# A change to a kernel

A Trainium2 kernel in raw Bass. Each change is traced through the code before it is run; then its result is given, and at the end why.

## The inputs

From the reference program:

~~~python
D_MODEL = 1024
BATCH = 1
SEQ = 128
DEPTH = 2
DEC_BATCH = 1
DEC_SEQ = 256
PAST_LEN = 128
GRID_W = 64
EPS = 1e-6
N_MOD = 6
POOL_GROUPS = 4
POOL_WINDOWS = (2, 4, 8, 16)
POOL_DIM = D_MODEL // 2
POOL_GROUP_DIM = POOL_DIM // POOL_GROUPS
ATT_HEADS = 4
ATT_QK_DIM = 64
ATT_V_DIM = 2 * ATT_QK_DIM
ATT_QK_TOTAL = ATT_HEADS * 2 * ATT_QK_DIM
ATT_DIM = ATT_HEADS * ATT_V_DIM
ROPE_BASE = 10000.0
Q_BLOCK = 128
SSD_DIM = D_MODEL // 2
SSD_HEAD_DIM = 64
SSD_HEADS = SSD_DIM // SSD_HEAD_DIM
SSD_GROUPS = 2
SSD_STATE = 128
SSD_CONV_W = 3
SSD_CHUNK = 128
SSD_XBC_DIM = SSD_DIM + 2 * SSD_GROUPS * SSD_STATE
MIX_DIM = POOL_DIM + ATT_DIM + SSD_DIM
IN_SIZES = (POOL_DIM, ATT_QK_TOTAL, ATT_QK_TOTAL, ATT_DIM, SSD_DIM, SSD_XBC_DIM, 2 * SSD_HEADS)
IN_DIM = sum(IN_SIZES)
FFN_DIM = ((8 * D_MODEL // 3 + 127) // 128) * 128
FFN_CONV_W = 3
kernel_name = 'hybrid_flow_prefix_trunk'
~~~

The reference program's inputs, by name, type and shape:

~~~text
x_prompt: float32 [1, 128, 1024]
x_sample: float32 [1, 256, 1024]
c: float32 [1, 1024]
cache_attn_k: float32 [1, 2, 128, 4, 2, 64]
cache_attn_v: float32 [1, 2, 128, 4, 128]
state_ssd: float32 [1, 2, 2, 8, 64, 128]
c_ctx: float32 [1024]
w_mod: float32 [2, 1024, 6144]
b_mod: float32 [2, 6144]
norm1_g: float32 [2, 1024]
w_in: float32 [2, 1024, 3600]
pool_w: float32 [2, 4, 128, 128]
pool_scale: float32 [2, 512]
att_lambda: float32 [2, 4, 64]
att_subln_g: float32 [2, 128]
ssd_conv_w: float32 [2, 3, 1024]
ssd_conv_b: float32 [2, 1024]
ssd_dt_bias: float32 [2, 2, 8]
ssd_A_log: float32 [2, 2, 8]
ssd_D: float32 [2, 8]
ssd_norm_g: float32 [2, 512]
w_gate: float32 [2, 1024, 3072]
b_gate: float32 [2, 3072]
w_branch: float32 [2, 1536, 1024]
w_out: float32 [2, 1024, 1024]
norm2_g: float32 [2, 1024]
ffn_w_up: float32 [2, 1024, 5632]
ffn_conv_w: float32 [2, 3, 5632]
ffn_conv_b: float32 [2, 5632]
ffn_w_down: float32 [2, 2816, 1024]
final_norm_g: float32 [1024]
~~~

## The kernel

This version passes the check below. Parts that the changes do not touch are left out, as marked.

~~~python
from contextlib import ExitStack
import numpy as np
import concourse.bass as bass
from concourse import mybir
F32 = mybir.dt.float32
F32R = mybir.dt.float32r
ALU = mybir.AluOpType
ACT = mybir.ActivationFunctionType
AX = mybir.AxisListType
P = 128
D = 1024
KT = D // P
DEPTH = 2
SEQ, LAT, PAST = 128, 256, 128
# ... lines 15 to 17 left out
T = CTX0 + SEQ
SEGS = ((0, LAT), (CTX0, T))
(A0, A1), (B0, B1) = SEGS
# ... lines 21 to 31 left out
FT = FFN // P
NEG = -1e30
TINY = 1e-37
XBC, UU, QQ, KK, VV, ZZ, GATE, BRANCH, OUT, UP, DOWN = (
# ... lines 36 to 41 left out
G_OF = {g: i for i, g in enumerate(GROUPS)}
# ... lines 43 to 46 left out
UNITS = ([(XBC, j, 0) for j in range(8)] + [(UU, j, 0) for j in range(4)] + [(QQ, j, 0) for j in range(4)]
# ... lines 48 to 51 left out
NU = len(UNITS)
U_OF = {u: i for i, u in enumerate(UNITS)}
AHEAD = 3
NRAW, NMOD, NHL = 4, 2, 3
JOINT = 3
# ... lines 57 to 83 left out
BEHIND = (JOINT, UP0 + JOINT, NU + JOINT, NU + UP0 + JOINT)
def joint_place(u):
    return next((u - u0 for u0 in (0, UP0) if u0 <= u < u0 + JOINT), None)
def updates(u):
    kind, _j, part = UNITS[u]
    return kind == OUT or kind == DOWN and part == 2
def closing_unit(g):
    kind, j = GROUPS[g]
# ... lines 92 to 94 left out
def done_after(u):
    kind, j, part = UNITS[u]
# ... lines 97 to 120 left out
MOD_NO = {lu: i for i, lu in enumerate(MODS)}
# ... lines 122 to 134 left out
for _u, (_k, _j, _c) in enumerate(UNITS):
# ... lines 136 to 185 left out
def norm_number(l, nth):
    return 2 * l + nth - 1
def count(l, per, i):
    return l * per + i + 1
class Steps:
    def __init__(self, eng, sem):
        self.eng, self.sem, self.n = eng, sem, 0
# ... lines 193 to 196 left out
def tables():
# ... lines 198 to 221 left out
    for g, w in enumerate(WINDOWS):
# ... lines 223 to 231 left out
def build(nc, wstream, whead, par, bias, tab, xs, xp, cvec, cvec_rows, kc, vc, st0, fng, y, newk, newv, news):
    ctx = ExitStack()
    with ctx:
        def sb(name, shape, dt=F32, where=ctx):
            return where.enter_context(nc.sbuf_tensor(name, shape, dt))
        def sem(name):
            return ctx.enter_context(nc.semaphore(name))
# ... lines 239 to 243 left out
        hh = sb("hh", [P, KT, T], F32R)
# ... lines 245 to 349 left out
        misc = ctx.enter_context(nc.psum_tensor("misc", [P, 512], F32))
        mixes = ctx.enter_context(nc.psum_tensor("mixes", [P, 3, 512], F32))
        mix5 = mixes[:, 0, :]
        mix6 = mixes[:, 1, :]
        mix7 = mixes[:, 2, :]
        dtc = gates[:, 13, :]
        head_bank = [(mix7, mix5)[p % 2][:, 8 * (p // 2):8 * (p // 2) + 8] for p in range(KT // 2)]
        wt_bank = (acc[3], misc[:, :])
        mz = misc[:, 0:T]
        LAST = slice(3 * P, 4 * P)
        def score_banks(t):
            if t < 2:
                return mix5[:, 0:PAST + LAT], mix6[:, 0:PAST + LAT]
            return mix5[:, LAST], mix6[:, LAST]
        def weight_tiles(i, t):
            if t < 2:
                return pr[:, i % 2, 0, :], pr[:, i % 2, 1, :]
            return sqa[:, 0:P], prc[:, :]
        def turned(i):
            a0 = (PAST + LAT) * (i % 2)
            return at_[:, a0:a0 + P * (3 if i % 2 == 0 else 4)]
        def value_bank(t):
            return (mix5, mix7, mix6)[t][:, LAST]
        SUM_BANKS = (misc, mix5)
        row_banks = (rowf, rowb)
        ring = [cv[:, 0, :], cv[:, 1, :], th[:, 0, :], th[:, 1, :]]
        def prm_(name, i=0, n=1):
            at = PAR[name][0] + i
            return prm[:, at:at + n]
        wdt = prm_("wdt", 0, KT * 16).rearrange("p (k c) -> p k c", k=KT)
        def tab_(name):
            at, n = TAB[name]
            return tb[:, at:at + n]
        ident, ones, le, ge = (tab_(n) for n in ("ident", "ones", "le", "ge"))
        tri, neg = (le, ge), (tab_("negf"), tab_("negb"))
        cos, sin = tab_("cos"), tab_("sin")
        edge = tab_("edge").rearrange("p (g s k) -> p g s k", g=4, s=2)
        cs_in = sem("cs_in")
        x_in = sem("x_in")
        tab_in = sem("tab_in")
        ones_in = sem("ones_in")
        rows_made = sem("rows_made")
        part_done = sem("part_done")
        part_in = sem("part_in")
        head_in = [sem(f"head_in{j}") for j in range(KT)]
        head_done = sem("head_done")
        scale_ready = sem("scale_ready")
        affine_done = sem("affine_done")
        fg_in = sem("fg_in")
        par_in = [sem(f"par_in{l}") for l in range(DEPTH)]
        cache_in = sem("cache_in")
        state_in = sem("state_in")
        raw_in = [sem(f"raw_in{i}") for i in range(NRAW)]
        mod_in = [sem(f"mod_in{i}") for i in range(NMOD)]
        hi_done = sem("hi_done")
        hi_left = sem("hi_left")
        joint_left = sem("joint_left")
        lo_done = sem("lo_done")
        pool_lo_done = sem("pool_lo_done")
        unit_used = sem("unit_used")
        branch_half = sem("branch_half")
        mod_used = sem("mod_used")
        crow_in = sem("crow_in")
        crow_tanh = sem("crow_tanh")
        crow_ready = sem("crow_ready")
        cs_ready = sem("cs_ready")
        cs_tanh = sem("cs_tanh")
        cs_half = sem("cs_half")
        wt_done = sem("wt_done")
        wt_in = sem("wt_in")
        misc_done = sem("misc_done")
        z_ss = sem("z_ss")
        zeroed = sem("zeroed")
        sq_done = sem("sq_done")
        sq_sum = sem("sq_sum")
        sq_last = sem("sq_last")
        prescaled = sem("prescaled")
        rs_ready = sem("rs_ready")
        sum_half = sem("sum_half")
        rs_half = sem("rs_half")
# ... lines 430 to 435 stand in the diff
        cv_done = sem("cv_done")
        cv_tanh = sem("cv_tanh")
        cv_out = sem("cv_out")
        par_ready = sem("par_ready")
        lam_exp = sem("lam_exp")
        lam_sum = sem("lam_sum")
        wd_hi = sem("wd_hi")
        u_in = sem("u_in")
        pooled = sem("pooled")
        pads = sem("pads")
        op_done = sem("op_done")
        qk_in = sem("qk_in")
        qk_done = sem("qk_done")
        v_in = sem("v_in")
        z_tanh = sem("z_tanh")
        z_done = sem("z_done")
        dt_in = sem("dt_in")
        dt_raw = sem("dt_raw")
        dt_log = sem("dt_log")
        dt_floor = sem("dt_floor")
        ln_done = sem("ln_done")
        adt_done = sem("adt_done")
        ada_done = sem("ada_done")
        runs_out = sem("runs_out")
        rows_in = [sem(f"rows_in{d}") for d in range(2)]
        sm_done = sem("sm_done")
        ede_done = sem("ede_done")
        wdc_done = sem("wdc_done")
        s_done = sem("s_done")
        nm_done = sem("nm_done")
        exp_done = sem("exp_done")
        a_done = sem("a_done")
        tr_done = sem("tr_done")
        at_done = sem("at_done")
        av_done = sem("av_done")
        o_done = sem("o_done")
        rooted = sem("rooted")
        ot_done = sem("ot_done")
        ors_done = sem("ors_done")
        on_done = sem("on_done")
        xt_done = sem("xt_done")
        xt_in = sem("xt_in")
        xw_done = sem("xw_done")
        cst_done = sem("cst_done")
        st_done = sem("st_done")
        xk_done = sem("xk_done")
        xwe_done = sem("xwe_done")
        ends_done = sem("ends_done")
        ends_kept = sem("ends_kept")
        d_done = sem("d_done")
        e_done = sem("e_done")
        eb_done = sem("eb_done")
        m_done = sem("m_done")
        y_done = sem("y_done")
        yz_done = sem("yz_done")
        zsq_done = sem("zsq_done")
        zsq_sum = sem("zsq_sum")
        zrs_done = sem("zrs_done")
        zn_done = sem("zn_done")
        g_done = sem("g_done")
        gb_done = sem("gb_done")
        mg_done = sem("mg_done")
        k_out = sem("k_out")
        v_out = sem("v_out")
        st_out = sem("st_out")
        y_scaled = sem("y_scaled")
        y_ready = sem("y_ready")
        y_out = sem("y_out")
        dve_step = sem("dve_step")
        act_step = sem("act_step")
        pool_step = sem("pool_step")
        SP_N1, SP_OP, SP_OT, SP_Z, SP_MG, SP_N2, SP_FF = 0, 8, 12, 16, 20, 28, 36
        NSPLIT = SP_FF + FT
        F_N1, F_MG, F_N2, F_FF = 0, 8, 16, 24
        NFULL = F_FF + FT
        def raw_slot(u):
            return u % NRAW
        def raw_value(l, u):
            return 16 * (l * (NU // NRAW) + u // NRAW + 1)
        def wait_lo(eng, n):
# ... lines 516 to 540 left out
        def _(sp):
# ... lines 542 to 551 left out
            for i, (l, kind, u) in enumerate(STREAM):
                if i == JOINT:
# ... lines 554 to 556 left out
                if i == JOINT + 1:
# ... lines 558 to 568 left out
            for i, (j0, j1) in enumerate(Y_PARTS):
# ... lines 570 to 573 left out
        def _(pool):
# ... lines 575 to 603 left out
            def pooling(l, j):
# ... lines 605 to 619 left out
                for (a, b), u0 in zip(SEGS, (ULAT, UCTX)):
                    n = b - a
                    step.then(nc.gpsimd.tensor_scalar(out[:, a:b], win[:, u0:u0 + n], 1.0 / WINDOWS[j], None, ALU.mult))
                    nc.gpsimd.tensor_tensor(out[:, a:a + PADL], win[:, u0:u0 + PADL], edge[:, j, 0, :], ALU.mult)
                    step.then(nc.gpsimd.tensor_tensor(out[:, b - PADL:b], win[:, u0 + n - PADL:u0 + n],
                                                      edge[:, j, 1, :], ALU.mult))
                    ins = nc.gpsimd.tensor_tensor(out[:, a:b], out[:, a:b], ut[:, j, u0:u0 + n], ALU.subtract)
# ... lines 627 to 633 left out
            def load_rows(l, y_):
# ... lines 635 to 641 left out
                for d, bank in enumerate(row_banks):
# ... lines 643 to 647 left out
            for l in range(DEPTH):
# ... lines 649 to 654 left out
                for u in range(NU):
# ... lines 656 to 701 left out
                    if u >= DOWN0 and UNITS[u][2] == 2:
                        if u == DOWN0 + 2:
                            pool.wait_ge(misc_done, count(l, NMISC, M_N2))
                        sum_square(UNITS[u][1], norm_number(l + 1, 0))
# ... lines 706 to 709 left out
        def _(pe):
            mm = nc.tensor.matmul
            def mean_squares(l, i):
                n = norm_number(l, i == M_N2)
                misc_turn(l, i)
                pe.wait_ge(sq_sum, POOLED_SQ * (n + 1))
                for (a0, a1), bank in zip(SEGS, SUM_BANKS):
                    mm(bank[:, a0:a1], ones, sqa[:, a0:a1], start=True, stop=False)
                pe.wait_ge(sq_done, KT + (KT - 1) * (n + 1))
                for (a0, a1), bank in zip(SEGS, SUM_BANKS):
                    mm(bank[:, a0:a1], ones, th[:, (KT - 2) % 2, a0:a1], start=False, stop=False)
                pe.wait_ge(sq_last, 2 * n + 1)
                mm(mz[:, A0:A1], ones, th[:, (KT - 1) % 2, A0:A1], start=False, stop=True).then_inc(sum_half, 1)
                pe.wait_ge(sq_last, 2 * n + 2)
                mm(mix5[:, B0:B1], ones, th[:, (KT - 1) % 2, B0:B1], start=False, stop=True).then_inc(misc_done, 1)
            def fill_gap():
                for _ in range(GAP_PRODUCTS):
                    mm(mix6[:, 0:T], ident, tb[:, 0:T], start=True, stop=True)
            def conditioning_rows():
                for v in range(2):
                    for k in range(KT):
                        last = mm(acc[2 * v + k // 4][:, P * (k % 4):P * (k % 4) + P],
# ... lines 732 to 746 left out
            def shift_products(j):
# ... lines 748 to 751 left out
                for k in range(KT):
                    g = k % 4
                    last = mm(mix6[32 * g:32 * g + 32, P * i:P * i + P], cpad[:, k, :], head[:, 2 * j, P * k:P * k + P],
                              start=(k < 4), stop=(k >= 4))
                return last
            def scale_products(j):
                p = j // 2
                n, at = PE_SCALE.index(j), P * head_slots(p).index(KT + j)
                for k in range(KT):
# ... lines 761 to 763 left out
                    last = mm(mix6[32 * g:32 * g + 32, at:at + P], cpad[:, k, :], wt[:, n % NWT, k, :],
                              start=(k < 4), stop=(k >= 4))
                return last
            def head_sums(p):
                pe.wait_ge(part_in, p + 1)
                for i in range(len(head_slots(p))):
                    last = mm(head_bank[p][:, 2 * i:2 * i + 2], part[:, P * i:P * i + P], tab_("sel")[:, 0:2],
                              start=True, stop=True)
                last.then_inc(head_done, 1)
            def first_joint():
                def weights(i, k):
                    return wh[:, i, P * k:P * k + P], wl[:, i, P * k:P * k + P]
                def high_products(k, i):
                    w1, w2 = weights(i, k)
                    mm(acc[i][:, 0:T], w1, hh[:, k, :], start=(k == 0), stop=False)
                    mm(acc[i][:, 0:T], w2, hh[:, k, :], start=False, stop=False)
                def low_product(k, i):
                    return mm(acc[i][:, 0:T], weights(i, k)[0], hl[:, k, :], start=False, stop=(k == KT - 1))
                def tile(k, between=None):
                    if k == 0:
                        for i in range(JOINT):
                            wait_lo(pe, i)
                    pe.wait_ge(h_hi, count(0, NSPLIT, SP_N1 + k))
                    for i in range(JOINT):
# ... lines 788 to 790 left out
                    pe.wait_ge(h_lo, count(0, NSPLIT, SP_N1 + k))
                    for i in range(JOINT):
# ... lines 793 to 811 left out
                pe.wait_ge(h_hi, count(0, NSPLIT, SP_N1 + k - 1))
                high_products(k - 1, 0)
                pe.wait_ge(h_lo, count(0, NSPLIT, SP_N1 + k - 1))
                low_product(k - 1, 0)
                pe.wait_ge(h_hi, count(0, NSPLIT, SP_N1 + k))
                high_products(k, 0)
                pe.wait_ge(h_lo, count(0, NSPLIT, SP_N1 + k))
                low_product(k, 0).then_inc(unit_used, 1)
                for i in range(1, JOINT):
                    high_products(k - 1, i)
                    low_product(k - 1, i)
                    high_products(k, i)
                    low_product(k, i).then_inc(unit_used, 1)
            def first_squares():
                for j in range(KT):
                    pe.wait_ge(sq_done, j + 1)
                    last = mm(mz, ones, sq0[:, j, :], start=(j == 0), stop=(j == KT - 1))
                last.then_inc(misc_done, 1)
            def misc_turn(l, i):
                if i:
                    misc_read(pe, l, i - 1)
                elif l:
                    misc_read(pe, l - 1, NMISC - 1)
            def three(out, sh, sl, mhi, mlo, start, stop):
                mm(out, sh, mhi, start=start, stop=False)
                mm(out, sh, mlo, start=False, stop=False)
                return mm(out, sl, mhi, start=False, stop=stop)
            def unit(l, u):
                kind, j, part = UNITS[u]
                s = (l * NU + u) % NHL
                wait_lo(pe, l * NU + u)
                def blk(b):
                    return wh[:, s, P * b:P * b + P], wl[:, s, P * b:P * b + P]
                def open_bank(g):
                    if g >= BANKS:
                        group_read(pe, l, g - BANKS)
                    return acc[g % BANKS]
                if kind == VV:
                    for c in range(NCH):
                        g = G_OF[(VV, c)]
                        bank = acc[g % BANKS] if part else open_bank(g)
                        tok = slice(CHUNK0[c], CHUNK0[c] + P)
                        for kk in range(2):
                            k = 2 * part + kk
                            wsl = slice(4 * P * kk, 4 * P * kk + 4 * P)
                            last = three(bank[:, :], hh[:, k, tok], hl[:, k, tok], wh[:, s, wsl], wl[:, s, wsl],
                                         k == 0, k == KT - 1)
                elif kind == BRANCH:
                    b = j // KT
                    src = ((hh, hl, 0), (hh, hl, 4), (osh, osl, 0))[b]
                    for jj in range(2):
                        g = G_OF[(BRANCH, j + jj)]
                        bank = open_bank(g)
                        for k in range(4):
                            if jj == 0 and j % KT == 0:
                                pe.wait_ge(h_lo, count(l, NSPLIT, (SP_OP, SP_OT, SP_Z)[b] + k))
                            w1, w2 = blk(4 * jj + k)
                            last = three(bank[:, 0:T], w1, w2, src[0][:, src[2] + k, :], src[1][:, src[2] + k, :],
                                         k == 0, k == 3)
                        if jj == 0:
                            last.then_inc(branch_half, 1)
                elif kind == DOWN:
                    g = G_OF[(DOWN, j)]
                    k0, k1 = DOWN_CUTS[part]
                    bank = open_bank(g) if part == 0 else acc[g % BANKS]
                    for k in range(k0, k1):
                        if j == 0:
                            pe.wait_ge(h_lo, count(l, NSPLIT, SP_FF + k))
                        w1, w2 = blk(k - k0)
                        last = three(bank[:, 0:T], w1, w2, ah[:, k, :], al[:, k, :], k == 0, k == FT - 1)
                else:
                    g = G_OF[(kind, j)]
                    bank = open_bank(g)
                    first = SP_MG if (kind, j) == (OUT, 0) else None
                    srch, srcl = (mh, ml) if kind == OUT else (hh, hl)
                    late = (KT - 2, KT - 1) if first is not None else ()
                    for k in range(KT - len(late)):
                        if first is not None:
                            pe.wait_ge(h_lo, count(l, NSPLIT, first + k))
                        w1, w2 = blk(k)
                        last = three(bank[:, 0:T], w1, w2, srch[:, k, :], srcl[:, k, :], k == 0, k == KT - 1)
                    for k in late:
                        pe.wait_ge(h_hi, count(l, NSPLIT, first + k))
                        w1, w2 = blk(k)
                        mm(bank[:, 0:T], w1, srch[:, k, :], start=False, stop=False)
                        mm(bank[:, 0:T], w2, srch[:, k, :], start=False, stop=False)
                    for k in late:
                        pe.wait_ge(h_lo, count(l, NSPLIT, first + k))
# ... lines 900 to 906 stand in the diff
                    g = G_OF[(kind, i)]
                    if g >= BANKS:
                        group_read(pe, l, g - BANKS)
                    banks.append(acc[g % BANKS])
                def weights(i, k):
                    s = (l * NU + u0 + i) % NHL
                    return wh[:, s, P * k:P * k + P], wl[:, s, P * k:P * k + P]
# ... lines 914 to 925 stand in the diff
                        if i == 0 and k == KT - 3:
                            last.then_inc(joint_left, 1)
                pe.wait_ge(h_lo, count(l, NSPLIT, split0 + KT - 2))
                product(0, KT - 2)
                pe.wait_ge(h_hi, count(l, NSPLIT, split0 + KT - 1))
                w1, w2 = weights(0, KT - 1)
                mm(banks[0][:, 0:T], w1, hh[:, KT - 1, :], start=False, stop=False)
                mm(banks[0][:, 0:T], w2, hh[:, KT - 1, :], start=False, stop=False)
                pe.wait_ge(h_lo, count(l, NSPLIT, split0 + KT - 1))
                mm(banks[0][:, 0:T], w1, hl[:, KT - 1, :], start=False, stop=True).then_inc(unit_used, 1)
                for i in range(1, JOINT):
                    product(i, KT - 2)
                    product(i, KT - 1).then_inc(unit_used, 1)
            def time_steps(l):
                misc_turn(l, M_DT)
                pe.wait_ge(par_ready, l + 1)
                for half, src in enumerate((hh, hl)):
                    for k in range(KT):
                        g = 32 * (k % 4)
                        last = mm(mz[g:g + 32, :], wd[:, k, :], src[:, k, :].bitcast(F32),
                                  start=(half == 0 and k < 4), stop=(half == 1 and k >= 4))
                last.then_inc(misc_done, 1)
            def time_transposes(l):
                misc_turn(l, M_DTT)
                for c in range(NCH):
                    last = mm(mz[:, 16 * c:16 * c + 16], dtc[:, CHUNK0[c]:CHUNK0[c] + P], tab_("sel"),
                              start=True, stop=True)
                last.then_inc(misc_done, 1)
            def cumulative(l):
                misc_turn(l, M_SM)
                pe.wait_ge(adt_done, l + 1)
                a3 = adt[:, :].rearrange("p (c h) -> p c h", c=NCH)
                n = NCH * SSD_H
                for d in range(2):
                    mm(mz[:, n * d:n * d + n], tri[d], a3[:, :, SSD_H * d:SSD_H * d + SSD_H], start=True, stop=True)
                mm(mz[:, 2 * n:4 * n], ones, adt[:, :], start=True, stop=True)
                pe.wait_ge(ada_done, l + 1)
                for c in range(NCH):
                    for d in range(2):
                        last = mm(mz[32 * c:32 * c + 32, 2 * P:3 * P], ada[:, c, d, :], tri[d], start=(d == 0), stop=(d == 1))
                last.then_inc(misc_done, 1)
            def scores(l, i):
                h, chunks = TASKS[i]
                if i % 2 == 0:
                    pe.wait_ge(qk_done, count(l, 2 * HEADS, 2 * h + 1))
                if i == 0:
                    pe.wait_ge(cache_in, 32 * (l + 1))
                if i:
                    pe.wait_ge(exp_done, count(l, HEADS * NCH, last_part(i - 1)))
                if i and i % 2 == 0:
                    pe.wait_ge(o_done, count(l, NATT, i - 2))
                for t in chunks:
                    nk, k0 = (PAST + LAT, 0) if t < 2 else (SEQ, PAST + CTX0)
                    for m_, out in enumerate(score_banks(t)):
                        q = slice(QK * m_, QK * m_ + QK)
                        for n in range(2):
                            half = slice(HALF * n, HALF * n + HALF)
                            tok = slice(CHUNK0[t] + HALF * n, CHUNK0[t] + HALF * n + HALF)
                            last = mm(out[half, :], qt[q, h, tok], kt_[q, h, k0:k0 + nk], start=True, stop=True)
                last.then_inc(s_done, 1)
            def transposes(l, i):
                pe.wait_ge(a_done, count(l, NATT, i))
                if i:
                    pe.wait_ge(at_done, count(l, NATT, i - 1))
                elif l == 0:
                    pe.wait_ge(scale_ready, KT // 2)
                for b in range(3):
                    last = nc.tensor.transpose(mix7[:, P * b:P * b + P], pr[:, i % 2, 0, P * b:P * b + P], ident)
                if i % 2:
                    last = nc.tensor.transpose(mix7[:, LAST], weight_tiles(i, 2)[0], ident)
                last.then_inc(tr_done, 1)
            def values(l, i):
                if i == 0:
                    pe.wait_ge(v_in, count(l, NCH, NCH - 1))
                pe.wait_ge(at_done, count(l, NATT, i))
                if i % 2 == 0 or i == NATT - 1:
                    pe.wait_ge(exp_done, count(l, HEADS * NCH, last_part(min(i + 1, NATT - 1))))
                if i:
                    pe.wait_ge(o_done, count(l, NATT, i - 1))
                for n, t in VALUES[i]:
                    h = TASKS[n][0]
                    tiles = (0, 1, 2) if t < 2 else (3,)
                    for b, v in enumerate(tiles):
                        last = mm(value_bank(t), turned(n)[:, P * v:P * v + P], vv[:, v, P * h:P * h + P],
                                  start=(b == 0), stop=(b == len(tiles) - 1))
                last.then_inc(av_done, 1)
            def chunk(l, c):
# ... lines 1013 to 1022 left out
                for g in range(2):
                    last = mm(mix6[:, P * (2 + g):P * (3 + g)], xbc[:, 4 + g, tok], xbc[:, 6 + g, tok],
                              start=True, stop=True)
                last.then_inc(xt_done, 1)
            def chunk_state(l, k):
# ... lines 1028 to 1033 left out
                for g in range(2):
                    last = mm(mix7[:, 2 * P * g:2 * P * g + 2 * P], bg[:, c, P * g:P * g + P],
                              xw[:, 2 * P * g:2 * P * g + 2 * P], start=True, stop=True)
                last.then_inc(cst_done, 1)
            def end_states(l):
                pe.wait_ge(xwe_done, 2 * (l + 1))
                for d, bank in enumerate((mix6, mix7)):
                    for g in range(2):
                        last = mm(bank[:, 2 * P * g:2 * P * g + 2 * P], bge[:, P * g:P * g + P],
                                  xwe[:, d, 2 * P * g:2 * P * g + 2 * P], start=True, stop=True)
                    last.then_inc(ends_done, 1)
            def scan_out(l, y_):
# ... lines 1046 to 1061 left out
                for i0 in (0, 2):
                    for n in range(nt):
                        for i in (i0, i0 + 1):
                            out = mix7[64 * (i % 2):64 * (i % 2) + 64, P * (i // 2):P * (i // 2) + P]
                            s_, m_ = term(i, n)
                            last = mm(out, s_, m_, start=(n == 0), stop=(n == nt - 1))
                last.then_inc(y_done, 1)
            def mixers(l, s):
# ... lines 1070 to 1081 left out
                if SLOT_PW <= s < SLOT_PW + 4:
# ... lines 1083 to 1085 left out
                    mm(mz, prm_("plw", P * j, P), gates[:, 16 + j, :], start=True, stop=True).then_inc(misc_done, 1)
# ... lines 1087 to 1090 left out
                if SLOT_A <= s < SLOT_A + 2:
# ... lines 1092 to 1096 left out
                    for i, bank in enumerate((mix5, mix6)):
# ... lines 1098 to 1105 left out
                if s == SLOT_RMS + 1:
                    misc_turn(l, M_SSD)
                    pe.wait_ge(xt_in, count(l, NCH, NCH - 1))
                    for g, bank in enumerate(SUM_BANKS):
                        pe.wait_ge(zsq_sum, 2 * l + g + 1)
                        mm(bank[:, 0:T], ones, rst[:, 2 * g, :], start=True, stop=True).then_inc(misc_done, 1)
# ... lines 1112 to 1136 left out
        def _(act):
# ... lines 1138 to 1153 left out
            def inv_rms(l, i, n):
# ... lines 1155 to 1161 left out
                else:
                    act.wait_ge(h_full, count(l - 1, NFULL, F_N2 + KT - 1))
                act.wait_ge(sum_half, norm_number(l, i == M_N2) + 1)
                step.then(af(rs[:, A0:A1], mz[:, A0:A1], ACT.Ln, bias=eps, scale=1.0 / n))
                af(rs[:, A0:A1], rs[:, A0:A1], ACT.Exp, scale=-0.5).then_inc(rs_half, 1)
                act.wait_ge(misc_done, count(l, NMISC, i))
                step.then(af(rs[:, B0:B1], mix5[:, B0:B1], ACT.Ln, bias=eps, scale=1.0 / n))
                af(rs[:, B0:B1], rs[:, B0:B1], ACT.Exp, scale=-0.5).then_inc(rs_ready, 1)
            def high(l, full, dst, src):
                if full is not None:
                    act.wait_ge(h_full, count(l, NFULL, full))
                af(dst, src, ACT.Copy).then_inc(h_hi, 1)
            def ahead(l, u):
                n = l * NU + u + AHEAD
                if n < DEPTH * NU:
                    hi(n // NU, n % NU)
            def affine(b, scale, shift0, j):
                for v, (a0, a1) in enumerate(SEGS):
                    last = af(b[:, a0:a1], b[:, a0:a1], ACT.Identity, bias=mod[:, shift0 + j, v:v + 1],
                              scale=scale[:, j, v:v + 1])
                step.then(last)
            def transposed(j):
                n = PE_SCALE.index(j)
                if n >= NWT:
                    act.wait_ge(part_done, PE_SCALE[n - NWT] // 2 + 1)
                for half in range(2):
                    act.wait_ge(wt_done, 2 * n + half + 1)
                    af(wt[:, n % NWT, 4 * half:4 * half + 4, :].rearrange("p k c -> p (k c)"), wt_bank[half],
                       ACT.Copy).then_inc(wt_in, 1)
            def head_part(p):
                act.wait_ge(part_done, p + 1)
                if p:
                    act.wait_ge(head_done, p)
                n = P * len(head_slots(p))
                af(part[:, 0:n], mix6[:, 0:n], ACT.Copy).then_inc(part_in, 1)
            def first_high(j):
                b = ring[j % 4]
                if j in DVE_AFFINE:
                    act.wait_ge(affine_done, DVE_AFFINE.index(j) + 1)
                else:
                    act.wait_ge(h_full, F_N1 + j + 1)
                    act.wait_ge(scale_ready, j // 2 + 1)
                    affine(b, sc1, 0, j)
                high(0, None, hh[:, j, :], b)
            def first_norm():
                transposed(2)
                first_high(0)
                head_part(1)
                first_high(1)
                transposed(4)
                first_high(2)
                head_part(2)
                first_high(3)
                first_high(4)
                first_high(5)
                transposed(6)
                head_part(3)
                first_high(6)
                first_high(7)
            def prescale(l, nth):
                scale = sc2 if nth else sc1
                act.wait_ge(scale_ready, KT // 2 + 2 * l + nth)
                if nth:
                    act.wait_ge(h_lo, count(l, NSPLIT, SP_MG + KT - 1))
                else:
                    act.wait_ge(h_lo, count(l - 1, NSPLIT, NSPLIT - 1))
                for j in range(2):
                    for v, (a0, a1) in enumerate(SEGS):
                        last = af(ring[j][:, a0:a1], x[:, j, a0:a1], ACT.Identity, scale=scale[:, j, v:v + 1])
                    last.then_inc(prescaled, 1)
            def norm(l, nth):
                scale, shift0 = (sc2, 3 * KT) if nth else (sc1, 0)
                for j in range(KT):
                    b = ring[j % 4]
                    if j == 0:
                        act.wait_ge(full_half, norm_number(l, nth) + 1)
                    else:
                        act.wait_ge(h_full, count(l, NFULL, (F_N2 if nth else F_N1) + j))
                    if j < 2:
                        for v, (a0, a1) in enumerate(SEGS):
# ... lines 1242 to 1247 stand in the diff
                        high(l, None, hh[:, j, :], b)
                act.preload_act_table_set(TANH_EXP)
            def params(l):
                act.wait_ge(par_in[l], 16)
                if l:
                    act.wait_ge(wdc_done, l)
                af(eal[:, :], prm_("alog", 0, 16), ACT.Exp)
                af(wd[:, :, 0:16], wdt, ACT.Copy).then_inc(wd_hi, 1)
                act.wait_ge(lam_sum, l + 1)
                af(lams[:, 2:4], lams[:, 0:2], ACT.Exp).then_inc(lam_exp, 1)
            def row_tanh(n, rows, junk):
                act.wait_ge(crow_in, 16 * n)
                for v in range(2):
                    af(junk[:, v, :], rows[:, v, :], ACT.Tanh, scale=0.5).then_inc(crow_tanh, 1)
            def square(n, j):
                act.wait_ge(x_new, KT * n + j + 1)
                if j >= 2:
                    act.wait_ge(sq_sum, POOLED_SQ * n + j - 1)
                af(th[:, j % 2, :], x[:, j, :], ACT.Square).then_inc(sq_done, 1)
            def evac(l, g):
                kind, j = GROUPS[g]
                bank = acc[g % BANKS]
                group_done(act, l, g)
                if kind in (XBC, UP):
                    n = j if kind == XBC else 8 + j
                    w, b = ("cw", "cb") if kind == XBC else ("fw", "fb")
                    b_ = j % 2
                    tile = j if kind == XBC else (j // 2 + FT * (j % 2))
                    if kind == XBC and j < 2 or kind == UP and j < 2:
                        act.wait_ge(h_lo, count(l, NSPLIT, (SP_N1 if kind == XBC else SP_N2) + KT - 1))
                    elif kind == UP and b_ == 1:
                        act.wait_ge(h_lo, count(l, NSPLIT, SP_FF + j // 2 - 1))
                    else:
                        act.wait_ge(cv_out, count(l, 8 + FT, j - 2 if kind == XBC else 8 + j // 2 - 1))
                    af(cv[:, b_, :], bank[:, 0:T], ACT.Identity, bias=prm_(b, tile), scale=prm_(w, 3 * tile + 1)) \
                        .then_inc(cv_init, 1)
                elif kind == UU:
                    act.wait_ge(pads, l + 1)
                    af(ut[:, j, ULAT:ULAT + LAT], bank[:, 0:LAT], ACT.Copy)
                    af(ut[:, j, UCTX:UCTX + SEQ], bank[:, CTX0:T], ACT.Copy).then_inc(u_in, 1)
                elif kind in (QQ, KK):
                    dst = qt[:, j, :] if kind == QQ else kt_[:, j, PAST:PAST + T]
                    af(dst, bank[:, 0:T], ACT.Copy).then_inc(qk_in, 1)
                elif kind == VV:
                    af(vv[:, 1 + j, :], bank[:, :], ACT.Copy).then_inc(v_in, 1)
                elif kind == ZZ:
                    if j < 2:
                        act.wait_ge(cv_out, count(l, 8 + FT, 7))
                    else:
                        act.wait_ge(z_done, count(l, 4, j - 2))
                    af(th[:, j % 2, :], bank[:, 0:T], ACT.Tanh, scale=0.5).then_inc(z_tanh, 1)
                elif kind == GATE:
                    if j >= 16:
                        act.wait_ge(op_done, count(l, 4, 3))
                    if j >= LATE_TILE:
                        act.wait_ge(mod_used, MOD_NO[l, LATE[-1]] + 1)
                    af(gates[:, j, :], bank[:, 0:T], ACT.Tanh, bias=bgh[:, j:j + 1], scale=0.5).then_inc(g_done, 1)
            def conv_silu(l, g):
                kind, j = GROUPS[g]
                n = j if kind == XBC else 8 + j
                if kind == XBC or kind == UP and j % 2 == 0:
                    act.wait_ge(cv_done, count(l, NCONV, n))
                    b_ = j % 2
                    if kind == UP and j:
                        act.wait_ge(h_full, count(l, NFULL, F_FF + j // 2 - 1))
                    af(th[:, b_, :], cv[:, b_, :], ACT.Tanh).then_inc(cv_tanh, 1)
            def probabilities(l, i):
                act.wait_ge(nm_done, count(l, NATT, i))
                if i >= 2:
                    act.wait_ge(tr_done, count(l, NATT, i - 2))
                    act.wait_ge(a_done, count(l, NATT, i - 2))
                n = 0
                for t in TASKS[i][1]:
                    for out, bank in zip(weight_tiles(i, t), score_banks(t)):
                        last = af(out, bank, ACT.Exp, bias=nmb[:, i % 2, n:n + 1], scale=SCALE,
                                  accum_out=rsm[:, i % 2, n:n + 1])
                        n += 1
                    last.then_inc(exp_done, 1)
            def mixers(l, s):
                if s in TURN_AT:
# ... lines 1328 to 1334 left out
                if s in VALUE_AT:
                    i = VALUE_AT[s]
                    act.wait_ge(av_done, count(l, NATT, i))
                    for d, (n, t) in enumerate(VALUES[i]):
# ... lines 1339 to 1368 left out
                if SLOT_A <= s < SLOT_A + 2:
                    for i, bank in enumerate((mix5, mix6)):
# ... lines 1371 to 1373 left out
                if scan_task(s) is not None:
                    y_ = scan_task(s)
                    if y_ // 2 < 2:
# ... lines 1377 to 1380 left out
                        for d, bank in enumerate(row_banks):
# ... lines 1382 to 1391 left out
                if s == SLOT_RMS + 1:
                    act.preload_act_table_set(LN_EXP)
                    for g, bank in enumerate(SUM_BANKS):
# ... lines 1395 to 1407 left out
            for l in range(DEPTH):
# ... lines 1409 to 1418 left out
                for u in range(NU):
# ... lines 1420 to 1430 left out
                    if UNITS[u] in ((OUT, 4, 0), (DOWN, 4, 2)):
# ... lines 1432 to 1441 left out
                    if u == MIX0 + SLOT_SPLIT:
                        group_done(act, l, G_OF[(GATE, 23)])
                        act.wait_ge(op_done, count(l, 4, 3))
                        for i in range(4):
                            high(l, None, hh[:, i, :], ut[:, i, 0:T])
# ... lines 1447 to 1453 left out
                    if u == ENDS_KEEP:
                        act.wait_ge(h_lo, count(l, NSPLIT, SP_OP + 3))
# ... lines 1456 to 1477 left out
                    if MIX0 <= u <= MIX0 + SLOT_RMS + 1:
                        s = u - MIX0
                        mixers(l, s)
                        if s == SLOT_SPLIT + 1:
                            act.wait_ge(on_done, HEADS * (l + 1))
                            for i in range(4):
                                high(l, None, hh[:, 4 + i, :], ot[:, i, :])
# ... lines 1485 to 1494 left out
        def _(dve):
# ... lines 1496 to 1511 left out
            def low(l, i, dst, src, high_):
                dve.wait_ge(h_hi, count(l, NSPLIT, i))
# ... lines 1514 to 1518 left out
            def norm(l, nth):
                split0, shift0 = (SP_N2, 3 * KT) if nth else (SP_N1, 0)
                def full(j):
                    if j < 2:
                        dve.wait_ge(prescaled, 2 * norm_number(l, nth) + j + 1)
                        if j == 0:
                            dve.wait_ge(rs_half, norm_number(l, nth) + 1)
                            tt(ring[0][:, A0:A1], ring[0][:, A0:A1], rs[:, A0:A1], ALU.mult).then_inc(full_half, 1)
                            dve.wait_ge(rs_ready, 2 * l + nth + 1)
# ... lines 1528 to 1531 left out
                    if j >= 4:
                        dve.wait_ge(h_lo, count(l, NSPLIT, split0 + j - 4))
                    tt(ring[j % 4], x[:, j, :], rs[:, :], ALU.mult).then_inc(h_full, 1)
                def low_tile(j):
                    if j >= 2:
                        low(l, split0 + j, hl[:, j, :], ring[j % 4], hh[:, j, :])
                        return
                    dve.wait_ge(h_hi, count(l, NSPLIT, split0 + j))
                    for v, (a0, a1) in enumerate(SEGS):
                        last = stt(out=hl[:, j, a0:a1], in0=ring[j][:, a0:a1], scalar=mod[:, shift0 + j, v:v + 1],
                                   in1=hh[:, j, a0:a1].bitcast(F32), op0=ALU.add, op1=ALU.subtract)
# ... lines 1543 to 1550 left out
            def first_full(j):
                if j >= 4:
                    dve.wait_ge(h_lo, count(0, NSPLIT, SP_N1 + j - 4))
                tt(ring[j % 4], x[:, j, :], rs[:, :], ALU.mult).then_inc(h_full, 1)
            def first_affine(j):
                dve.wait_ge(h_full, F_N1 + j + 1)
                b = ring[j % 4]
                for v, (a0, a1) in enumerate(SEGS):
                    last = ts(b[:, a0:a1], b[:, a0:a1], sc1[:, j, v:v + 1], mod[:, j, v:v + 1], ALU.mult, ALU.add)
                last.then_inc(affine_done, 1)
            def first_low(j):
                low(0, SP_N1 + j, hl[:, j, :], ring[j % 4], hh[:, j, :])
# ... lines 1563 to 1604 left out
            def head_scale(p):
# ... lines 1606 to 1612 left out
                for t, tiles in ((0, [j0, j0 + 1]), (2, on_pe)):
                    if tiles:
                        a0, a1 = tiles[0], tiles[-1] + 1
                        last = tt(mod[:, a0:a1, :], bank[:, t:t + a1 - a0, :],
                                  bm[:, a0:a1].unsqueeze(2).to_broadcast([P, a1 - a0, 2]), ALU.add)
# ... lines 1618 to 1675 left out
            def branch(l, g):
# ... lines 1677 to 1686 left out
                if b == 2:
                    dve.wait_ge(gb_done, count(l, 24, j))
                    dve.wait_ge(mg_done, count(l, KT, jj))
                    if jj >= 2:
                        dve.wait_ge(h_hi, count(l, NSPLIT, SP_MG + jj - 2))
                    tt(cv[:, j % 2, :], gates[:, jj, :], gates[:, j, :], ALU.add).then_inc(h_full, 1)
                    low_merged.append(jj)
            def update(l, g):
# ... lines 1695 to 1697 left out
                for v, (a0, a1) in enumerate(SEGS):
                    gate = g1h[:, j, v:v + 1] if kind == OUT else mod[:, 5 * KT + j, v:v + 1]
                    last = stt(out=x[:, j, a0:a1], in0=acc[g % BANKS][:, a0:a1], scalar=gate, in1=x[:, j, a0:a1],
# ... lines 1701 to 1709 left out
                    tt(th[:, j % 2, a0:a1], x[:, j, a0:a1], x[:, j, a0:a1], ALU.mult).then_inc(sq_last, 1)
                if j < KT - 1:
                    last.then_inc(x_new, 1)
            def sum_square(l, j):
                n = norm_number(l, 1)
# ... lines 1715 to 1721 left out
            def softmax_max(l, i):
                dve.wait_ge(s_done, count(l, NATT, i))
                for n, t in enumerate(TASKS[i][1]):
# ... lines 1725 to 1730 left out
            def softmax_mix(l, i):
                h, chunks = TASKS[i]
                for j, t in enumerate(chunks):
# ... lines 1734 to 1767 left out
            def decays(l, y_):
# ... lines 1769 to 1772 left out
                for d, bank in enumerate(row_banks):
# ... lines 1774 to 1804 left out
            def mixers_a(l, s):
# ... lines 1806 to 1831 left out
                if s == SLOT_SPLIT:
                    for i in range(4):
                        low(l, SP_OP + i, hl[:, i, :], ut[:, i, 0:T], hh[:, i, :])
# ... lines 1835 to 1865 left out
            def mixers_b(l, s):
# ... lines 1867 to 1889 left out
                if s == SLOT_SPLIT + 1:
                    for i in range(4):
                        low(l, SP_OT + i, hl[:, 4 + i, :], ot[:, i, :], hh[:, 4 + i, :])
# ... lines 1893 to 1908 left out
            for l in range(DEPTH):
# ... lines 1910 to 1947 left out
                for u in range(NU):
# ... lines 1949 to 1971 left out
                    last_merged = UNITS[u] == (BRANCH, 3 * KT - 2, 0)
# ... lines 1973 to 2017 left out
            def weighted_tiles(j0, j1, a0, a1):
                b = yt[:, j0:j1, a0:a1]
                return tt(b, b, rs[:, a0:a1].unsqueeze(1).to_broadcast([P, j1 - j0, a1 - a0]), ALU.mult)
# ... lines 2021 to 2032 left out
def _stream(w_in, w_gate, w_branch, w_out, w_up, w_down, w_mod):
# ... lines 2034 to 2036 left out
    for what, n in [("mod", m) for m in range(MODT)] + [("w", u) for u in range(NU)]:
        if what == "mod":
            a = w_mod[:, P * n:P * n + P].T
        else:
            kind, j, part = UNITS[n]
# ... lines 2042 to 2061 left out
def kernel(**inputs):
# ... lines 2063 to 2094 left out
    for i, (l, what, u) in enumerate(STREAM):
# ... lines 2096 to 2131 left out
~~~

## The check

Each version is built for the chip and then run in the instruction-level simulator with its race detector on. The run must end, and the outputs must be finite and agree with the reference within bounds. A version can fail by a data race, a semaphore race, a deadlock, NaN or inf, wrong values, a read of memory that it has not written, or a refusal by the build. The simulator fills memory that was never written with NaN and refuses most reads of bytes that still belong to an earlier tile. The race detector takes semaphore waits and drains, with what follows from them, as order. Queue order serves between TensorE's matmuls and transposes, except in the row-tile case below; on another engine it does not order a compute instruction's write after an earlier compute instruction's read, whatever the distance. It also counts as data races, when nothing orders them, two engines on one PSUM bank and 32-partition quadrant, reads included; two matmuls from different row tiles of one tiling mode into one bank and quadrant; and two Pool instructions in which different Q7 cores both read or both write the same 16 partitions, the cores being counted from each operand's start partition. A wait on an engine's compute instruction covers its earlier compute instructions. Most reads of SBUF or PSUM bytes last written under another tensor's name are refused, padding included.

## Change 1, to the kernel above

~~~diff
--- before.py
+++ after.py
@@ -430,6 +430,7 @@
         full_half = sem("full_half")
         h_full = sem("h_full")
         h_hi = sem("h_hi")
+        first_half = sem("first_half")
         h_lo = sem("h_lo")
         x_new = sem("x_new")
         cv_init = sem("cv_init")
@@ -900,7 +901,7 @@
                         last = mm(bank[:, 0:T], blk(k)[0], srcl[:, k, :], start=False, stop=(k == KT - 1))
                 last.then_inc(unit_used, 1)
             def joint(l, u0, split0):
-                kind = UNITS[u0][0]
+                kind, nth = UNITS[u0][0], norm_number(l, u0 > 0)
                 banks = []
                 for i in range(JOINT):
                     wait_lo(pe, l * NU + u0 + i)
@@ -914,12 +915,22 @@
                 def product(i, k):
                     w1, w2 = weights(i, k)
                     return three(banks[i][:, 0:T], w1, w2, hh[:, k, :], hl[:, k, :], k == 0, k == KT - 1)
+                for v, (a0, a1) in enumerate(SEGS):
+                    if v == 0:
+                        pe.wait_ge(first_half, nth + 1)
+                    else:
+                        pe.wait_ge(h_hi, count(l, NSPLIT, split0))
+                    for i in range(JOINT):
+                        w1, w2 = weights(i, 0)
+                        mm(banks[i][:, a0:a1], w1, hh[:, 0, a0:a1], start=(v == 0), stop=False)
+                        mm(banks[i][:, a0:a1], w2, hh[:, 0, a0:a1], start=False, stop=False)
                 for k in range(KT - 2):
-                    pe.wait_ge(h_hi, count(l, NSPLIT, split0 + k))
-                    for i in range(JOINT):
-                        w1, w2 = weights(i, k)
-                        mm(banks[i][:, 0:T], w1, hh[:, k, :], start=(k == 0), stop=False)
-                        mm(banks[i][:, 0:T], w2, hh[:, k, :], start=False, stop=False)
+                    if k:
+                        pe.wait_ge(h_hi, count(l, NSPLIT, split0 + k))
+                        for i in range(JOINT):
+                            w1, w2 = weights(i, k)
+                            mm(banks[i][:, 0:T], w1, hh[:, k, :], start=False, stop=False)
+                            mm(banks[i][:, 0:T], w2, hh[:, k, :], start=False, stop=False)
                     pe.wait_ge(h_lo, count(l, NSPLIT, split0 + k))
                     for i in range(JOINT):
                         last = mm(banks[i][:, 0:T], weights(i, k)[0], hl[:, k, :], start=False, stop=False)
@@ -1242,6 +1253,8 @@
                             if j == 0 and v:
                                 act.wait_ge(h_full, count(l, NFULL, (F_N2 if nth else F_N1) + j))
                             last = af(hh[:, j, a0:a1], b[:, a0:a1], ACT.Identity, bias=mod[:, shift0 + j, v:v + 1])
+                            if j == 0 and v == 0:
+                                last.then_inc(first_half, 1)
                         last.then_inc(h_hi, 1)
                     else:
                         affine(b, scale, shift0, j)
~~~

### Trace

1. Hunks in order.
   - Hunk 1 adds one semaphore, `first_half`.
   - Hunk 2, in PE `joint`, computes `nth = norm_number(l, u0 > 0)`.
   - Hunk 3, in `joint`, splits the two high products of tile k = 0 by token segment. Segment A waits on `first_half`, and segment B waits on `h_hi`. The products touch the three banks in `banks` and read `hh[:, 0, :]`, `wh` and `wl`. The loop over k skips the high products at k = 0, and `start=(k == 0)` becomes `start=False`.
   - Hunk 4, in ACT `norm`, increments `first_half` after the `hh[:, 0, A0:A1]` write. No buffer is new.

2. Semaphore supply. The printed list, expanded (8 of `head_in`, 4 of `raw_in`, 2 each of `par_in`, `mod_in`, `rows_in`), comes to roughly 140. The Trainium skill's overview gives 256 per NeuronCore, of which some are reserved; one more should still fit.

3. Wait values. `norm_number(l, nth)` is `2 * l + nth - 1`.
   - `joint` for the UP units of l = 0 gives 2·0+1−1 = 0 and waits for 1.
   - l = 1, u0 = 0 gives 1 and waits for 2.
   - l = 1, UP gives 2 and waits for 3.
   - The layer 0, u0 = 0 case has its own `first_joint`, and ACT uses `first_norm` there, which never touches `first_half`.
   - ACT `norm` increments once per call under `if j == 0 and v == 0`. Its own wait `full_half, norm_number(l, nth) + 1` uses the same numbering: 1, 2, 3. The counts match.
   - All increments come from ACT in order, and PE is the only waiter. The third cannot stand in for the second, since each rises by one on one engine and the waits are thresholds. No semaphore race follows.

4. Is `last` at v = 0 the intended instruction? The line before is `last = af(hh[:, j, a0:a1], b[:, a0:a1], ACT.Identity, ...)`, so `first_half` sits on the A-half write itself. At v = 1 `last` is rebound before `last.then_inc(h_hi, 1)`, so each instruction carries one increment and `h_hi` keeps its count. At j = 1 nothing is added.

5. RAW on `hh[:, 0, A0:A1]`. PE waits for `first_half`, then reads `hh[:, 0, a0:a1]` with a0:a1 = 0:256. ACT may at that time be writing columns CTX0:T of the same tile. The column ranges are disjoint, as segments in SEGS. For v = 1, PE waits on `h_hi, count(l, NSPLIT, split0)`, which is the increment after the B write. Both halves are written before they are read.

6. PSUM flags. For bank i:
   - v = 0, first product: `start=True` on columns 0:256. The Trainium skill's PSUM page says this clears the bits of the whole 2 KiB bank on the quadrants written, then overwrites and sets the bits of its columns.
   - v = 0, second product: `start=False` on the same columns, so it adds.
   - v = 1, first product: `start=False` on columns CTX0:T. Those bits were cleared by the v = 0 start, so this overwrites whatever the earlier group left and sets the bits.
   - v = 1, second product: adds.
   - k = 0 low product: `start=False` over 0:T, all bits set, adds.
   - k = 1..5: `start=False`, adds. Then `product(i, KT - 2)` has k = 6 with start False, and k = 7 closes.
   
   Could a second start wipe segment A? `start=(v == 0)` is False at v = 1, so no. Could the B columns add onto stale sums? The clear covers the bank rather than the output, so they cannot. The three banks are distinct `acc` entries, and each gets its own v = 0 start before any v = 1 product. The sum contains w1·hh and w2·hh for each column once, as before.

7. Bank reuse, the riskiest question. PE now opens `banks` before the B half of `hh` exists. For l = 1, u0 = 0, g = 0..2 gives no `group_read` when g < BANKS, so order against the readers of layer 0's DOWN groups must come from elsewhere. It used to come through `h_hi`. The DVE `update` reads `acc[g % BANKS][:, a0:a1]` segment by segment, with `sq_last` rising per segment. Suspicion: the A-half chain (`sq_last` 2n+1 → `sum_half` → `rs_half`) could let PE write a bank while DVE still reads segment B of the last tile.
   - `first_half` also follows ACT's `wait_ge(full_half, norm_number + 1)`.
   - `full_half` is incremented by the DVE `tt(ring[0][:, A0:A1], ...)` in `norm`.
   - PE itself has already run `mean_squares`, whose B product waits `sq_last, 2 * n + 2`. That is the DVE square of segment B of the last tile, which reads the `x` made by the segment B `stt`.
   
   A wait on a DVE instruction covers the earlier ones, so the last `acc` read is ordered before `joint`'s first product, twice over.

8. The UP joint at l = 0 and l = 1. Here `if g >= BANKS: group_read(pe, l, g - BANKS)` remains ahead of the new products. The OUT updates of those banks are also covered through the same `sq_last` wait. Closed.

9. Bank conflicts with other engines in the new window. ACT may still be in the B part of `norm`, reading SBUF. Its `inv_rms` read `mz` and `mix5` earlier in its queue, and those are the `misc` and `mixes` tensors, apart from `acc`. DVE between `full_half` and the B scaling uses `ring` and `rs`, both SBUF. Nobody else has a use for these `acc` banks until `unit_used` on k = 7.

10. WAR on `hh[:, 0]`. The ACT write is no earlier than before; only its announcement is. The next overwrite of `hh` comes at SLOT_SPLIT after `group_done(... (GATE, 23))`, or in the following norm behind the `h_lo` and `x` chain. Both follow the PE products on the in-order queue, so the added read moves no later than the reads it replaces.

11. Weights. `wait_lo(pe, l * NU + u0 + i)` for all three units precedes the new products. `weights(i, 0)` takes slot `(l * NU + u0 + i) % NHL`, and NHL = 3 gives three separate slots. `joint_left` still fires at i = 0, k = KT − 3 = 5.

12. Deadlock. PE waits for ACT's A write, ACT for `full_half`, and DVE for `prescaled` and `rs_half`. `rs_half` needs `sum_half`, which PE issued in `mean_squares` earlier in its queue. The next steps, `rs_ready` and `h_full`, need `misc_done` from the last product of `mean_squares`, also already issued. Nothing in that chain waits on a joint product.

13. Operand legality. Moving widths are 256 and T − CTX0 = 128, within 512. `mean_squares` issues products of those widths on these segments, and `hh` is sliced on its last dimension with unit step. Outputs start at partition 0 inside one bank.

14. Weighing. No fault was found. The riskiest new access is the early `start` on banks whose last readers worked by halves. It is closed by `pe.wait_ge(sq_last, 2 * n + 2)` and by `full_half` standing behind the whole DVE update. The next is the B-column overwrite without a start, closed by the whole-bank clear of the bits. The forecast is a pass.

Verdict before the run: it passes the check (chance of passing: 89 in 100).

### Result

The version passed the check. It also gave the right result on a Trainium2 chip.

## Why change 1 passed

A near version failed with a data race:

~~~text
RaceCondition: Single-core race (core 0)
WRITE(hh) without proper synchronization with prior op READ(hh) which is PE instruction #2101, but this WRITE is only synchronized with PE instructions through #2091.
Prior Instruction I-3577 :  PE Matmult out=[dt.float32@acc_set+512:[[2048, 128], [1, 256]]] in=[dt.float32r@hh_set:[[3072, 128], [1, 256]], dt.float32r@wl_set+2048:[[3072, 128], [1, 128]]] start_tensor_calc=False stop_tensor_calc=False tile_size=(128, 128) tile_position=(0, 0) 
[cut]
~~~

From that version to this one:

~~~diff
--- before.py
+++ after.py
@@ -918,5 +918,5 @@
                 for v, (a0, a1) in enumerate(SEGS):
                     if v == 0:
-                        pe.wait_ge(first_half, nth)
+                        pe.wait_ge(first_half, nth + 1)
                     else:
                         pe.wait_ge(h_hi, count(l, NSPLIT, split0))
~~~

The riskiest point is the threshold on the new semaphore. `first_half` rises once per ACT `norm` call. `nth = norm_number(l, u0 > 0)` gives 0, 1, 2 for the three joints, so `pe.wait_ge(first_half, nth + 1)` asks for 1, 2, 3. Each value is reached only by the increment on this norm's write of `hh[:, 0, a0:a1]`.

The near version waits for `nth`: 0, 1, 2. Zero is met at once, and the others by the previous norm, so PE may read the A half before ACT rewrites it. Its message fits. PE #2101 reads `hh_set` from offset 0, 256 wide, with `wl_set+2048` and `start_tensor_calc=False` into `acc_set+512`. That is the second A-half product, for tile 0, in the second bank of `acc`. The write is synchronized only through PE #2091. The message does not print the write; likely it is ACT's A-half write.

With `nth + 1` the read follows the write. The B columns then need no start. The code has `start=(v == 0)`, and a PSUM page of the Trainium skill says a first matmul clears the bits of its whole 2 KiB bank on the written quadrants. The first B product therefore overwrites.

The trace in hindsight. The forecast was right. Step 3 decided it: it formed 0, 1, 2 and waits of 1, 2, 3 against one increment per norm, exactly the lines where the near version differs. Step 6 closed the PSUM flags by the whole-bank clear, and step 7 the early bank opening by `sq_last, 2 * n + 2`. 

Steps 3, 7 and 12 rest in part on left-out call sites of `norm` and `mean_squares`; step 9 rests on left-out uses of `acc`. The simulator pass settles those orders for the checker, and the chip run gave the right result.

To carry over. When a wait moves to a new counting semaphore that rises once per norm, list threshold and increment for every call, and check that the threshold needs this call's increment. Where a product is split by columns inside one PSUM bank and later products still add onto both parts, check that only the first part starts the group.
